# A change to a kernel

A Trainium2 kernel in Tile for eight cores. Each change is traced through the code before it is run; then its result is given, and at the end why.

## The inputs

From the reference program:

~~~python
D_MODEL = 1024
BATCH = 1
SEQ = 512
DEPTH = 2
MIX_WIDTH = D_MODEL
CONV_WIDTH = MIX_WIDTH // 2
CONV_GROUPS = 8
CONV_K = 3
RET_HEADS = 4
RET_WIDTH = MIX_WIDTH - CONV_WIDTH
RET_HEAD_DIM = RET_WIDTH // RET_HEADS
CHUNK = 128
D_FF = 4 * D_MODEL
ROPE_BASE = 10000.0
EPS = 1e-6
N_MOD = 6
IN_SIZES = (CONV_WIDTH, CONV_WIDTH, CONV_WIDTH, RET_WIDTH, RET_WIDTH, RET_WIDTH, RET_WIDTH)
IN_COLS = sum(IN_SIZES)
IN_SPLITS = [int(s) for s in np.cumsum(IN_SIZES)[:-1]]
kernel_name = "hybrid_shortconv_retention_adaln_trunk"
_drawn_inputs = setup_float32
def setup_float32(seed: int = 0) -> dict:
    key = jax.random.key(0)
    ks = jax.random.split(key, 14)
    f32 = jnp.float32
    x = jax.random.normal(ks[0], (BATCH, SEQ, D_MODEL), f32)
    c = jax.random.normal(ks[1], (BATCH, D_MODEL), f32)
    norm1_g = 1.0 + 0.05 * jax.random.normal(ks[2], (DEPTH, D_MODEL), f32)
    w_in = jax.random.normal(ks[3], (DEPTH, D_MODEL, IN_COLS), f32) * D_MODEL ** -0.5
    conv_w = jax.random.normal(ks[4], (DEPTH, CONV_K, CONV_WIDTH), f32) * CONV_K ** -0.5
    ret_norm_g = 1.0 + 0.05 * jax.random.normal(ks[5], (DEPTH, RET_WIDTH), f32)
    w_out = jax.random.normal(ks[6], (DEPTH, MIX_WIDTH, D_MODEL), f32) * MIX_WIDTH ** -0.5
    norm2_g = 1.0 + 0.05 * jax.random.normal(ks[7], (DEPTH, D_MODEL), f32)
    w_up = jax.random.normal(ks[8], (DEPTH, D_MODEL, D_FF), f32) * D_MODEL ** -0.5
    w_down = jax.random.normal(ks[9], (DEPTH, D_FF, D_MODEL), f32) * D_FF ** -0.5
    w_ada = jax.random.normal(ks[10], (DEPTH, D_MODEL, N_MOD * D_MODEL), f32) * (0.5 * D_MODEL ** -0.5)
    b_ada = 0.02 * jax.random.normal(ks[11], (DEPTH, N_MOD * D_MODEL), f32)
    final_g = 1.0 + 0.05 * jax.random.normal(ks[12], (D_MODEL,), f32)
    return {"x": x, "c": c, "norm1_g": norm1_g, "w_in": w_in, "conv_w": conv_w,
            "ret_norm_g": ret_norm_g, "w_out": w_out, "norm2_g": norm2_g,
            "w_up": w_up, "w_down": w_down, "w_ada": w_ada, "b_ada": b_ada,
            "final_g": final_g}
def setup_float32(seed=0):
    import zlib
    import numpy as np
    out = dict(_drawn_inputs(seed))
    spreads = {}
    factors = {'ret_norm_g': 5.365}
    for name, (base, spread) in spreads.items():
        noise = np.random.default_rng([zlib.crc32(name.encode()), seed]).standard_normal(out[name].shape)
        drawn = base * np.exp(spread * noise) if base else spread * noise
        out[name] = __import__('jax').numpy.asarray(drawn.astype(out[name].dtype))
    for name, factor in factors.items():
        out[name] = (out[name] * factor).astype(out[name].dtype)
    return out
def setup_inputs():
    return {k: jnp.asarray(v).astype(jnp.bfloat16) for k, v in setup_float32(0).items()}
~~~

## The kernel

This version passes the check below. Parts that the changes do not touch are left out, as marked.

~~~python
import math
import numpy as np
import concourse.bass as bass
from concourse import mybir
BF = mybir.dt.bfloat16
F32 = mybir.dt.float32
ALU = mybir.AluOpType
ACT = mybir.ActivationFunctionType
P = 128
MM = 0.068
D = 1024
# ... lines 12 to 18 stand in the diff
MIX = 0.3
CONV_ON_POOL = ()
PACE = (21.0, 0.9)
CORES = ("core_a", "core_b", "hbm")
def input_shard_spec():
    return {
        "x": (None, None, CORES),
        "norm1_g": (None, CORES),
        "norm2_g": (None, CORES),
        "final_g": (CORES,),
        "ret_norm_g": (None, CORES[1:]),
        "conv_w": (None, None, CORES[1:]),
        "w_out": (None, None, CORES),
# ... lines 32 to 34 left out
def _tables():
# ... lines 36 to 45 left out
    const = np.concatenate([np.eye(P), rot, cos, sin], 1).astype(ml_dtypes.bfloat16)
# ... lines 47 to 63 left out
        self.idx, self.eng, self.dur, self.fn, self.deps, self.prio, self.alloc = idx, eng, dur, fn, deps, prio, alloc
        self.start = self.end = None
        self.at = prio
        self.link = None
class Plan:
# ... lines 69 to 71 left out
        self.slots = {}
    def slot(self, tag):
        rec = {"tag": tag, "readers": []}
        return rec
    def add(self, eng, dur, fn, deps, prio, alloc=None, reads=()):
# ... lines 77 to 89 left out
    def order(self, nbufs):
# ... lines 91 to 127 left out
        while left:
            best = None
            for e, lst in todo.items():
# ... lines 131 to 145 left out
                if pick is not None and (best is None or pick[2] < best[2]):
                    best = (e, pick[1], pick[2])
            e, t, st = best
            t.start, t.end = st, st + t.dur
            now[e] = t.end if e != "CLOCK" else 0.0
            if t.link is not None:
                sent.append(t)
            if t.alloc is not None:
                users[t.alloc["tag"]].append(t.alloc)
# ... lines 155 to 159 left out
def kernel(tc, ins, outs):
# ... lines 161 to 164 left out
    const_d = nc.inline_tensor(const_np, name="tab_const")
    dec_d = nc.inline_tensor(dec_np, name="tab_dec")
    x, w_in = ins["x"], ins["w_in"]
    from contextlib import ExitStack
    es = ExitStack()
    with es:
        res = es.enter_context(tc.sbuf_pool(name="res", bufs=1))
        wk = es.enter_context(tc.sbuf_pool(name="wk", bufs=3))
        pp = es.enter_context(tc.psum_pool(name="pp", bufs=8))
        def R(shape, dt, name, tag=None):
            return res.tile(shape, dt, name=name, tag=tag or name)
        def W(shape, dt, tag):
            return wk.tile(shape, dt, name=tag, tag=tag, bufs=BUFS.get(tag, 2))
        def PS(tag, name):
            return pp.tile([P, 512], F32, name=name, tag=tag, bufs=NBUFS[tag])
        def PSB(tag, name):
            return pp.tile([P, 1024], BF, name=name, tag=tag, bufs=NBUFS[tag])
        nc.scalar.preload_act_table_set("natural_log_exp_and_others")
# ... lines 183 to 188 stand in the diff
        nc.vector.memset(onesm[:], 1.0 / 128.0)
        epst = R([P, 1], F32, "epst")
        nc.vector.memset(epst[:], EPS)
        stat = R([P, 16 * P], BF, "stat")
        nc.vector.memset(stat[:], 0.0)
        zrow = R([P, 1280], BF, "zrow")
        nc.gpsimd.memset(zrow[:], 0.0)
        bpad = R([P, 4, P], BF, "bpad")
        nc.vector.memset(bpad[:], 0.0)
        pbuf = [R([P, 2 + T], BF, f"pbuf{l}") for l in range(2)]
        for l in range(2):
            nc.vector.memset(pbuf[l][:, 0:2], 0.0)
        const = R([P, 1280], BF, "const")
        ident = const[:, 0:128]
        rotm = const[:, 128:256]
        cosT = const[:, 256:768]
        sinT = const[:, 768:1280]
# ... lines 206 to 213 stand in the diff
        wup = [R([P, 8, 512], BF, "wup0"), None]
        wdn = [R([P, 4, D], BF, "wdn0"), None]
        wa2 = R([P, 8, 768], BF, "wa2", tag="wa2")
        mb = R([P, 8, 4], F32, "mb")
        mc = R([P, 8, 6], F32, "mc")
        yall = [[R([P, 8, P], BF, f"yall{l}_{c}") for c in range(NC)] for l in range(2)]
        h2all = [[R([P, 8, P], BF, f"h2all{l}_{c}") for c in range(NC)] for l in range(2)]
        rs = [[R([P, 8, P], BF, f"rs{l}_{c}") for c in range(NC)] for l in range(2)]
# ... lines 222 to 228 stand in the diff
        VT = R([P, 16], F32, "VT")
        own = {}
        st = {}
        plan = Plan()
        free_sems = []
        own_cols = bass.ds(pid * 128, P)
        loads = []
        pace = [0.0, 0.0]
        last_pe = [None]
# ... lines 238 to 246 stand in the diff
                prev = insts[len(loads) - flight[0]]
                inner = fn
                def fn():
                    inst = inner()
                    tc.add_manual_dep(inst.ins, prev[0].ins.name, gate_info, reason="bounds the loads in flight")
                    return inst
            box = [None]
            insts.append(box)
            if pace[1]:
                pace[0] += pace[1]
                gate = plan.add("CLOCK", 0.0, None, [], pace[0])
                deps = (*deps, gate)
                plain = fn
                def fn():
                    inst = plain()
                    if last_pe[0] is not None:
                        tc.add_manual_dep(inst.ins, last_pe[0].ins.name, gate_info, reason="paces the weight loads")
                    return inst
            final = fn
            def fn():
                box[0] = final()
            q = plan.add("SP", 0.46, fn, deps, 0)
            t = plan.add("DMA", dur, None, [(q, 0.7)], 0)
            loads.append(t)
            return (t, 1.0)
        def dma(dst, src):
            return lambda: nc.sync.dma_start(out=dst(), in_=src)
        L = {}
        wa_v = ins["w_ada"][0].rearrange("(k p) (m c) -> p k m c", p=P, m=6)
        def load_a(dur, fn, lag=0.8):
            q = plan.add("ACT", 0.4, fn, [], -200)
            return (plan.add("DMA", dur, None, [(q, lag)], 0), 1.0)
# ... lines 279 to 295 stand in the diff
            for q in range(n):
# ... lines 297 to 302 stand in the diff
        load_win(0, 2, 2)
        load(0.01, dma(lambda: zrow[0:1, 0:512], ins["b_ada"][0:1, bass.ds(pid * 512 + 2048, 512)]))
        load(0.01, dma(lambda: zrow[0:1, 512:1280], ins["b_ada"][1:2, bass.ds(pid * 768, 768)]))
# ... lines 306 to 313 stand in the diff
        def load_wdn(l, deps=()):
            for k in range(4):
                for hh in range(2):
                    L["wdn", l] = load(0.4, dma(lambda k=k, hh=hh: wdn[l][:, k, 512 * hh:512 * hh + 512], ins["w_down"][l][k * P:(k + 1) * P, 512 * hh:512 * hh + 512]), deps)
        load_wout(0)
        for k in range(0, 8, 2):
            L["wup", 0] = load(0.79, dma(lambda k=k: wup[0][:, k:k + 2, :], ins["w_up"][0][k * P:(k + 2) * P, :].rearrange("(k p) c -> p k c", p=P)))
        flight[0] = 5
        pace[0], pace[1] = PACE
        load_wdn(0)
        for k in range(8):
            L["wa2"] = load(0.6, dma(lambda k=k: wa2[:, k, :], ins["w_ada"][1][k * P:(k + 1) * P, bass.ds(pid * 768, 768)]))
        def bcast(dst, src, pat, dur, deps, prio, kind="repeat"):
# ... lines 327 to 333 stand in the diff
            b.link = t
            return (t, 0.25)
        AG = "R p f -> S p R f"
        PE, DVE, ACTE = "PE", "DVE", "ACT"
        add = plan.add
        act = nc.scalar.activation
        vec = nc.vector
        def mm(o, lhsT, rhs, start, stop):
            last_pe[0] = nc.tensor.matmul(o, lhsT, rhs, start=start, stop=stop)
        sidx = [0]
        def stats(key, src, dep, prio, tag="misc"):
# ... lines 345 to 347 left out
            def f_sq():
                d["sq"] = W([P, P], BF, "sq")
                act(d["sq"][:], src(), ACT.Square)
            t1 = add(ACTE, 0.2, f_sq, dep, prio)
            rec = plan.slot(tag)
            def f_mm():
                d["ps"] = PS(tag, "pst")
                mm(d["ps"][:, 0:P], ones[:], d["sq"][:], True, True)
            t2 = add(PE, MM, f_mm, [t1], prio, alloc=rec)
            def f_row():
                d["row"] = W([1, P], BF, "row")
                act(d["row"][:], d["ps"][0:1, 0:P], ACT.Copy)
            t3 = add(ACTE, 0.16, f_row, [t2], prio, reads=[rec])
            r = bcast(lambda: stat[0:8, i * P:(i + 1) * P], lambda: d["row"][:], "R p f -> S (R p) f", 0.01, [t3], prio)
            st["stat", key] = (i, r, t1)
            return t1
        def ln_ms(key, prio, tag="misc"):
            i, r, _ = st["stat", key]
            d = {}
            rec = plan.slot(tag)
            def f_mm():
                d["ps"] = PS(tag, "pss")
                mm(d["ps"][:, 0:P], ones[:], stat[:, i * P:(i + 1) * P], True, True)
            t1 = add(PE, MM, f_mm, [r], prio, alloc=rec)
# ... lines 372 to 374 left out
            t2 = add(ACTE, 0.25, f_ln, [t1], prio, reads=[rec])
            return d, t2
        def expo(d, name, dt, scale, dep, prio):
            def fn():
# ... lines 379 to 381 left out
        def rcol(key, prio, tag="misc"):
# ... lines 383 to 388 left out
            t1 = add(PE, 0.05, f_mm, [r], prio, alloc=rec)
# ... lines 390 to 393 left out
            t2 = add(ACTE, 0.5, f_a, [t1], prio, reads=[rec])
            return d, t2
        d0 = {}
        rx = plan.slot("misc")
        def f():
            d0["px"] = PSB("misc", "px")
            for c in range(NC):
                nc.tensor.transpose(d0["px"][:, c * P:(c + 1) * P], xo[:, c, :], ident)
        t_px = add(PE, 0.45, f, [L["xo"], L["const0"]], 0, alloc=rx)
        rc_ = plan.slot("misc")
        def f():
            d0["pc"] = PSB("misc", "pc")
            nc.tensor.transpose(d0["pc"][:, 0:8], crow[:], ident[0:8, 0:8])
        t_pc = add(PE, 0.12, f, [L["crow"], L["const0"]], 0, alloc=rc_)
        ce = R([P, 8], F32, "ce")
        cact = R([P, 8], BF, "cact")
        def f():
            act(ce[:], d0["pc"][:, 0:8], ACT.Exp, scale=-1.0)
            act(ce[:], ce[:], ACT.Ln, bias=1.0)
            act(ce[:], ce[:], ACT.Exp, scale=-1.0)
        t_ce = add(ACTE, 0.6, f, [t_pc], 0, reads=[rc_])
        t_cact = add(DVE, 0.1, lambda: vec.tensor_tensor(out=cact[:], in0=d0["pc"][:, 0:8], in1=ce[:], op=ALU.mult), [t_ce], 0, reads=[rc_])
# ... lines 416 to 421 left out
        def xview(sl):
            v = d0["px"][:, 0:512].rearrange("p (n q) -> p q n", n=NC)
            return v[:, sl.start // NC:sl.stop // NC, :]
        def q4(ap):
            return ap.rearrange("p (q n) -> p q n", n=NC)
        for g, sl in enumerate(groups):
            t_sq.append(add(ACTE, 0.2 + 0.14 * g, lambda sl=sl: act(q4(sq0[:, sl]), xview(sl), ACT.Square), [t_px, *t_sq], 0.05 + 0.05 * g, reads=[rx]))
        t_xres = add(DVE, 0.6, lambda: vec.tensor_copy(q4(xres[:].rearrange("p c t -> p (c t)")), xview(slice(0, 512))), [t_px, *t_sq], 0.5, reads=[rx])
        for g, sl in enumerate(groups):
# ... lines 431 to 433 left out
            rec = plan.slot("ff")
            def f(sl=sl, dd=dd):
                dd["ps"] = PS("ff", "ps0")
                mm(dd["ps"][:, sl], ones[:], sq0[:, sl], True, True)
            t = add(PE, n_ / 1200.0, f, [t_sq[g], t_r0.get("p")], q, alloc=rec)
            t_r0["p"] = t
            t = add(ACTE, 0.06 + n_ / 1200.0, lambda sl=sl, dd=dd: act(row0[:, sl], dd["ps"][0:1, sl], ACT.Copy), [t, t_r0.get("r")], q, reads=[rec])
            t_r0["r"] = t
            got = bcast(lambda sl=sl: stat[0:8, sl], lambda sl=sl: row0[:, sl], "R p f -> S (R p) f", 0.02, [t], q)
            rec2 = plan.slot("ff")
            def f(sl=sl, dd=dd):
                dd["ps1"] = PS("ff", "ps1")
                mm(dd["ps1"][:, sl], ones[:], stat[:, sl], True, True)
            t = add(PE, n_ / 1200.0, f, [got], q, alloc=rec2)
            t_ps1 = t
            t = add(ACTE, 0.1 + n_ / 1000.0, lambda sl=sl, dd=dd: act(ln0[:, sl], dd["ps1"][:, sl], ACT.Ln, bias=epst[:, 0:1], scale=1.0 / D), [t, t_r0.get(0)], q, reads=[rec2])
            t_r0[g] = add(ACTE, 0.1 + n_ / 1000.0, lambda sl=sl: act(ln0[:, sl], ln0[:, sl], ACT.Exp, scale=-0.5), [t], q)
        sidx[0] = 4
        rw = plan.slot("in")
        def f():
            warm = PS("in", "warm")
            for k in range(7):
                mm(warm[:], stat[:, 512:640], stat[:, 512:1024], True, True)
        add(PE, 3.0, f, [t_ps1], 50, alloc=rw)
# ... lines 458 to 486 stand in the diff
            def f(c=c, d=d):
                rr = ln0[:, c * P:(c + 1) * P]
                vec.scalar_tensor_tensor(out=rr, in0=xres[:, c, :], scalar=a1[:], in1=rr, op0=ALU.mult, op1=ALU.mult)
                d["hs"] = W([P, P], BF, "hs")
                vec.tensor_scalar(out=d["hs"][:], in0=rr, scalar1=vs[:, 2:3], scalar2=None, op0=ALU.add)
            t = add(DVE, 0.55, f, [t_r0[min(c, 1)], t_a1, t_xres], c + 2)
            rcv["h1", 0, c] = bcast(lambda c=c: h1[0][c][:], lambda d=d: d["hs"][:], AG, 0.73, [t], c + 2)
        def gemv(dst, wt, nt, boff, name, wdep, prio):
            d = {}
            rec = plan.slot("misc")
            prev = t_cact
            for m in range(nt):
                def f(m=m):
# ... lines 500 to 502 left out
                    for k in range(8):
                        mm(ps[:, m:m + 1], wt[:, k, m * P:(m + 1) * P], cact[:, k:k + 1], k == 0, False)
                    mm(ps[:, m:m + 1], zrow[:, boff + m * P:boff + (m + 1) * P], ones[:, 0:1], False, True)
                prev = add(PE, 0.3, f, [prev, wdep], prio, alloc=rec if m == 0 else None)
            def f():
                d["src"] = R([P, nt], F32, "src_" + name)
                vec.tensor_copy(d["src"][:], d["ps"][:, 0:nt])
            t = add(DVE, 0.07, f, [prev], prio, reads=[rec])
            return bcast(dst, lambda: d["src"][:], AG, 0.06, [t], prio), prev
        def bias_cols(tiles, sh, name, deps, prio):
# ... lines 513 to 515 left out
            t = add(DVE, 0.07, lambda: vec.tensor_copy(shb[:], sh()), deps, prio)
            rec = plan.slot("misc")
            for m in range(4):
                def f(m=m):
                    if m == 0:
                        d["ps"] = PS("misc", "psb")
                    for k in range(8):
                        mm(d["ps"][:, m:m + 1], tiles()[m][:, k, :], shb[:, k:k + 1], k == 0, k == 7)
                t = add(PE, 0.22, f, [t], prio, alloc=rec if m == 0 else None)
            t = add(DVE, 0.07, lambda: vec.tensor_copy(bc[:], d["ps"][:, 0:4]), [t], prio, reads=[rec])
            return bc, t
        def bias_row(tiles, sh, name, deps, prio):
            bc, t = bias_cols(tiles, sh, name, deps, prio)
# ... lines 529 to 531 left out
            rec2 = plan.slot("misc")
            def f():
                d["pt"] = PSB("misc", "pbt")
                for m in range(4):
                    nc.tensor.transpose(d["pt"][:, m * P:(m + 1) * P], bpad[:, m, :], ident)
            t = add(PE, 0.28, f, [t], prio, alloc=rec2)
            t = add(ACTE, 0.5, lambda: act(br[:].rearrange("p m c -> p (m c)"), d["pt"][:, 0:512], ACT.Copy), [t], prio, reads=[rec2])
            return br, t
        def pick(full, n, name):
            o = R([P, n], F32, name)
            def f():
                vec.tensor_copy(o[:].rearrange("p (m o) -> p m o", o=1), full[:].rearrange("p r m -> p (r m)").rearrange("p (m j) -> p m j", j=8)[:, :, bass.ds(pid_v, 1)])
# ... lines 544 to 548 left out
        r_mb, t_gb = gemv(lambda: mb[:], wa1, 4, 0, "mb", L["wa1"], 11)
        ob, fpick = pick(mb, 4, "own_b")
        a2_0 = R([P, 1], F32, "a2_0")
        t_ob = add(DVE, 0.1, fpick, [r_mb], 11)
        t_mb = add(DVE, 0.1, lambda: vec.scalar_tensor_tensor(out=a2_0[:], in0=ob[:, 2:3], scalar=1.0, in1=VT[:, 2:3], op0=ALU.add, op1=ALU.mult), [t_ob, t_vt], 11)
        own["g1", 0], own["g2", 0], own["a2", 0] = ob[:, 0:1], ob[:, 3:4], a2_0[:]
        own["bup", 0] = bias_cols(lambda: up_tiles(0), lambda: mb[:].rearrange("p r m -> p (r m)")[:, 8:16], "up0", [r_mb, L["wup", 0]], 15)
        P_C = 22
# ... lines 557 to 563 stand in the diff
            first = [True]
            for q in range(4):
                def f(q=q):
                    if q == 0:
                        alloc_win1(m)
                    return nc.sync.dma_start(out=win[1][m][:, 2 * q:2 * q + 2, :], in_=w_in[1][2 * q * P:(2 * q + 2) * P, bass.ds(offs[m], P)].rearrange("(k p) c -> p k c", p=P))
                L["win", 1, m] = load(0.37, f, [t_pa])
        for m in (2, 0, 1, 3):
            load_win1(m)
        load_wout(1)
        for k in range(8):
            def f(k=k):
                if k == 0:
                    wup[1] = R([P, 8, 768], BF, "wup1", tag="wa2")[:, :, 0:512]
                return nc.sync.dma_start(out=wup[1][:, k, :], in_=ins["w_up"][1][k * P:(k + 1) * P, :])
            L["wup", 1] = load(0.4, f, [L_gc])
        for k in range(4):
            for hh in range(2):
                def f(k=k, hh=hh):
                    if k == 0 and hh == 0:
                        alloc_wdn1()
                    return nc.sync.dma_start(out=wdn[1][:, k, 512 * hh:512 * hh + 512], in_=ins["w_down"][1][k * P:(k + 1) * P, 512 * hh:512 * hh + 512])
                L["wdn", 1] = load(0.4, f, [t_gb])
        oc, fpick = pick(mc, 6, "own_c")
        ac = R([P, 2], F32, "a_1")
        t_oc = add(DVE, 0.1, fpick, [r_mc], P_C)
        def f():
            vec.scalar_tensor_tensor(out=ac[:, 0:1], in0=oc[:, 1:2], scalar=1.0, in1=VT[:, 1:2], op0=ALU.add, op1=ALU.mult)
            vec.scalar_tensor_tensor(out=ac[:, 1:2], in0=oc[:, 4:5], scalar=1.0, in1=VT[:, 3:4], op0=ALU.add, op1=ALU.mult)
        t_mc = add(DVE, 0.2, f, [t_oc, t_vt], P_C)
        own["g1", 1], own["g2", 1] = oc[:, 2:3], oc[:, 5:6]
        own["a1", 1], own["a2", 1] = ac[:, 0:1], ac[:, 1:2]
        t_mod = [t_mb, t_mc]
        own["bin"] = bias_row(lambda: win[1], lambda: mc[:].rearrange("p r m -> p (r m)")[:, 0:8], "in1", [r_mc, L["win", 1, 2], L["win", 1, 0], L["win", 1, 1], L["win", 1, 3]], P_C + 3)
        own["bup", 1] = bias_cols(lambda: up_tiles(1), lambda: mc[:].rearrange("p r m -> p (r m)")[:, 24:32], "up1", [r_mc, L["wup", 1]], P_C + 12)
        rowt = R([P, 2, P], F32, "rowt")
        dg = R([P, 2, P], BF, "dg")
        def f():
            vec.tensor_scalar(out=dg[:, 0, :], in0=ident, scalar1=own["g2", 1], scalar2=None, op0=ALU.mult)
            vec.tensor_scalar(out=dg[:, 1, :], in0=ident, scalar1=VT[:, 4:5], scalar2=None, op0=ALU.mult)
        t = add(DVE, 0.3, f, [t_mc, t_vt], P_C + 20)
        rr_ = plan.slot("misc")
        def f():
            d0["prow"] = PS("misc", "prow")
            mm(d0["prow"][:, 0:256], ones[:], dg[:].rearrange("p a b -> p (a b)"), True, True)
# ... lines 609 to 613 left out
        def IN(l, c):
# ... lines 615 to 620 left out
            got = rcv["h1", l, c]
# ... lines 622 to 630 left out
            def f():
                d["pvg"] = PS("in", "pvg")
                for k in range(8):
                    mm(d["pvg"][:, 128:256], win[l][3][:, k, :], h[:, k, :], k == 0, lo and k == 7)
            t = add(PE, 8 * MM, f, [got, L["win", l, 3]], p + 0.1, alloc=rg)
            def f():
                for k in range(8):
                    mm(d["pvg"][:, 0:128], h[:, k, :], win[l][2][:, k, :], k == 0 and lo, lo and k == 7)
            tv = add(PE, 8 * MM, f, [got, t, L["win", l, 2]], p + 0.2)
            if lo:
                def f():
                    d["qk"] = W([P, 2, P], BF, "qk")
                    act(d["qk"][:].rearrange("p a b -> p (a b)"), d["pqk"][:, 0:256], ACT.Copy)
                d["t_qk"] = add(ACTE, 0.27, f, [tq], p + 0.3, reads=[rq])
                def f():
                    d["g"] = W([P, P], BF, "gt")
                    act(d["g"][:], d["pvg"][:, 128:256], ACT.Copy)
# ... lines 648 to 655 left out
                def f():
                    for m in range(2):
                        mm(d["pqk"][:, m * P:(m + 1) * P], br[:, m, :], dl["rms"][:], False, m == 1)
                tq = add(PE, 2 * MM, f, [tq, t_rms, t_br], p + 0.15)
                def f():
                    mm(d["pvg"][:, 128:256], br[:, 3, :], dl["rms"][:], False, False)
                    mm(d["pvg"][:, 0:128], dl["rms"][:], br[:, 2, :], False, True)
                tv = add(PE, 2 * MM, f, [tv, t_rms, t_br], p + 0.25)
                def f():
                    d["qk"] = W([P, 2, P], BF, "qk")
                    vec.tensor_tensor(out=d["qk"][:], in0=d["pqk"][:, 0:256].rearrange("p (a b) -> p a b", a=2), in1=dl["r"][:].unsqueeze(1).to_broadcast([P, 2, P]), op=ALU.mult)
                d["t_qk"] = add(DVE, 0.34, f, [tq, t_r], p + 0.3, reads=[rq])
                def f():
                    d["g"] = W([P, P], BF, "gt")
                    vec.tensor_tensor(out=d["g"][:], in0=d["pvg"][:, 128:256], in1=dl["r"][:], op=ALU.mult)
# ... lines 671 to 677 left out
            def f():
                vv[l][c] = R([P, P], BF, f"v{l}_{c}")
                act(vv[l][c][:], d["vr"][:], ACT.Identity, scale=-128.0, bias=d["vm"][:, 0:1])
            done["v", l, c] = add(ACTE, 0.2, f, [t], p + 1)
        def RA(l, c):
# ... lines 683 to 685 left out
            def f():
                d["t1"] = W([P, 2, P], BF, "t1")
                vec.tensor_tensor(out=d["t1"][:], in0=d["qk"][:], in1=cosT[:, c * P:(c + 1) * P].unsqueeze(1).to_broadcast([P, 2, P]), op=ALU.mult)
            t1 = add(DVE, 0.2, f, [d["t_qk"], L["tab"]], p)
            def f():
                d["t2"] = W([P, 2, P], BF, "t2")
                vec.tensor_tensor(out=d["t2"][:], in0=d["qk"][:], in1=sinT[:, c * P:(c + 1) * P].unsqueeze(1).to_broadcast([P, 2, P]), op=ALU.mult)
            t2 = add(DVE, 0.2, f, [d["t_qk"], L["tab"]], p)
            rr = plan.slot("misc")
            def f():
                d["prot"] = PS("misc", "prot")
                mm(d["prot"][:, 0:256], ident, d["t1"][:].rearrange("p a b -> p (a b)"), True, False)
                mm(d["prot"][:, 0:256], rotm, d["t2"][:].rearrange("p a b -> p (a b)"), False, True)
            t = add(PE, 4 * MM, f, [t1, t2], p, alloc=rr)
            def f():
                kr[l][c] = R([P, 2, P], BF, f"qkr{l}_{c}")
                act(kr[l][c][:].rearrange("p a b -> p (a b)"), d["prot"][:, 0:256], ACT.Copy)
# ... lines 703 to 706 left out
            def f():
                d["psc"] = PS("misc", "psc")
                for j in range(c + 1):
                    mm(d["psc"][:, j * P:(j + 1) * P], kr[l][j][:, 1, :], kr[l][c][:, 0, :], True, True)
            t = add(PE, (c + 1) * MM, f, [done["k", l, j] for j in range(c + 1)], p + 0.3, alloc=rsc)
            def f():
                d["sT"] = W([P, 512], BF, "sT")
                vec.tensor_tensor(out=d["sT"][:, 0:n], in0=d["psc"][:, 0:n], in1=dec[:, 512 - n:512], op=ALU.mult)
            t = add(DVE, 0.07 + 0.133 * (c + 1), f, [t, L["dec"]], p + 0.3, reads=[rsc])
            def f():
                d["pr"] = PS("pr", "pr")
                for j in range(c + 1):
                    mm(d["pr"][:, 256:384], vv[l][j][:], d["sT"][:, j * P:(j + 1) * P], j == 0, j == c)
            t_o = add(PE, (c + 1) * MM, f, [t] + [done["v", l, j] for j in range(c + 1)], p + 0.5, alloc=rp)
            def f():
                d["osq"] = W([P, P], BF, "osq")
                act(d["osq"][:], d["pr"][:, 256:384], ACT.Square)
            t = add(ACTE, 0.16, f, [t_o], p + 0.5, reads=[rp])
            t_var = add(PE, MM, lambda: mm(d["pr"][:, 384:512], onesm[:], d["osq"][:], True, True), [t], p + 0.6)
            def f():
                d["rstd"] = W([P, P], F32, "rstd")
                act(d["rstd"][:], d["pr"][:, 384:512], ACT.Ln, bias=epst[:, 0:1])
            t = add(ACTE, 0.25, f, [t_var], p + 0.6, reads=[rp])
            t_rstd = add(ACTE, 0.2, lambda: act(d["rstd"][:], d["rstd"][:], ACT.Exp, scale=-0.5), [t], p + 0.6)
            def f():
                d["e"] = W([P, P], F32, "ge")
                act(d["e"][:], d["g"][:], ACT.Exp, scale=-1.0)
# ... lines 734 to 736 left out
            def f():
                d["G1"] = W([P, P], BF, "G1")
                vec.scalar_tensor_tensor(out=d["G1"][:], in0=d["g"][:], scalar=VT[:, 5 + l:6 + l], in1=d["e"][:], op0=ALU.mult, op1=ALU.mult)
            t_g1 = add(DVE, 0.26, f, [t, t_vt], p + 0.4)
# ... lines 741 to 743 left out
            t = add(eng, cost[0], lambda: ce_.tensor_tensor(out=pb[:, 2 + c * P:2 + (c + 1) * P], in0=d["qk"][:, 0, :], in1=d["qk"][:, 1, :], op=ALU.mult), [d["t_qk"]], p + 0.45)
            done["pb", l, c] = t
            def f():
                d["cv"] = W([P, P], BF, "cv")
                ce_.tensor_scalar(out=d["cv"][:], in0=pb[:, c * P:c * P + P], scalar1=VT[:, w0:w0 + 1], scalar2=None, op0=ALU.mult)
            t = add(eng, cost[1], f, [t, t_vt, done.get(("pb", l, c - 1))], p + 0.45)
            for kk in (1, 2):
                t = add(eng, cost[2], lambda kk=kk: ce_.scalar_tensor_tensor(out=d["cv"][:], in0=pb[:, c * P + kk:c * P + kk + P], scalar=VT[:, w0 + kk:w0 + kk + 1], in1=d["cv"][:], op0=ALU.mult, op1=ALU.add), [t], p + 0.45)
            def f():
                d["G2"] = W([P, P], BF, "G2")
                vec.tensor_tensor(out=d["G2"][:], in0=d["g"][:], in1=d["cv"][:], op=ALU.mult)
            t_g2 = add(DVE, 0.135, f, [t, d["t_g"]], p + 0.45)
            def f():
                d["tmp"] = W([P, P], F32, "otmp")
                vec.tensor_tensor(out=d["tmp"][:], in0=d["pr"][:, 256:384], in1=d["G1"][:], op=ALU.mult)
            t = add(DVE, 0.2, f, [t_o, t_g1], p + 0.6, reads=[rp])
            t = add(DVE, 0.2, lambda: vec.tensor_tensor(out=d["tmp"][:], in0=d["tmp"][:], in1=d["rstd"][:], op=ALU.mult), [t, t_rstd], p + 0.6)
            def f():
# ... lines 762 to 768 stand in the diff
                d["hs"] = W([P, P], BF, "hs")
                vec.tensor_scalar(out=d["hs"][:], in0=xres[:, c, :], scalar1=scale, scalar2=None, op0=ALU.mult)
            t2 = add(DVE, 0.2, f, [t, *deps], p)
            r = bcast(dst, lambda: d["hs"][:], AG, 0.73, [t2], p)
            stats((key, l, c), lambda: xres[:, c, :], [t], p)
            return r, t2
        def OUT(l, c):
            p = prio_of(l, c, 3)
            d = {}
            rec = plan.slot("misc")
            def f():
                d["po"] = PS("misc", "pout")
                for k in range(8):
                    mm(d["po"][:, 0:P], wout[l][:, k, :], yall[l][c][:, k, :], k == 0, k == 7)
            t = add(PE, 8 * MM, f, [rcv["y", l, c], L["wout", l]], p, alloc=rec)
            t = add(DVE, 0.26, lambda: vec.scalar_tensor_tensor(out=xres[:, c, :], in0=d["po"][:, 0:P], scalar=own["g1", l], in1=xres[:, c, :], op0=ALU.mult, op1=ALU.add), [t, t_mod[l], done.get(("x", c))], p, reads=[rec])
            done["x", c] = t
            if l == 1:
                def f():
                    d["xb"] = W([P, P], BF, "xb")
                    act(d["xb"][:], xres[:, c, :], ACT.Copy)
                t2 = add(ACTE, 0.2, f, [t], p + 8)
                rx2 = plan.slot("misc")
                def f():
                    d["px"] = PSB("misc", "pxt")
                    nc.tensor.transpose(d["px"][:, 0:P], d["xb"][:], ident)
                t2 = add(PE, MM, f, [t2], p + 8, alloc=rx2)
                def f():
                    st["xt", c] = R([P, P], F32, f"xt{c}")
                    act(st["xt", c][:], d["px"][:, 0:P], ACT.Copy)
                done["xt", c] = add(ACTE, 0.16, f, [t2], p + 8, reads=[rx2])
            rcv["h2", l, c], _ = send_x(l, c, "s2", own["a2", l], lambda: h2all[l][c][:], t, [], p)
# ... lines 801 to 820 left out
                def f(hh=hh, sl=sl):
                    if hh == 0:
                        d["z"] = W([P, 4, P], BF, "uz")
                    vec.tensor_tensor(out=d["z"][:, 2 * hh:2 * hh + 2, :], in0=d["pu"][:, sl].rearrange("p (a b) -> p a b", a=2), in1=dl["r"][:].unsqueeze(1).to_broadcast([P, 2, P]), op=ALU.mult)
# ... lines 825 to 827 left out
                    def f(m=m):
                        if m == 0:
                            d["u"] = W([P, 512], BF, "u")
                        act(d["u"][:, m * P:(m + 1) * P], d["z"][:, m, :], ACT.Relu, bias=bc[:, m:m + 1])
                    tb.append(add(ACTE, 0.2, f, [ta, t_bc], p))
                def f(hh=hh, sl=sl):
                    if hh == 0:
                        d["u2"] = W([P, 512], BF, "u2")
                    vec.tensor_tensor(out=d["u2"][:, sl], in0=d["u"][:, sl], in1=d["u"][:, sl], op=ALU.mult)
                d["t_u"].append(add(DVE, 0.2, f, tb, p))
        def DN(l, c):
# ... lines 839 to 841 left out
            for part, ms in enumerate(((0, 1, 2, 3), (4, 5), (6, 7))):
# ... lines 843 to 853 left out
                def f(part=part, ms=ms):
# ... lines 855 to 857 left out
                    src = d["pd", part][:, 0:len(ms) * P]
# ... lines 859 to 870 left out
            def f():
                d["s1"] = W([P, 4, P], BF, "s1")
                vec.tensor_tensor(out=d["s1"][:], in0=r[:, 0:4, :], in1=r[:, 4:8, :], op=ALU.add)
            t = add(DVE, 0.34, f, [rcv["rs", l, c]], p)
            def f():
                d["s2"] = W([P, 2, P], F32, "s2")
                vec.tensor_tensor(out=d["s2"][:], in0=d["s1"][:, 0:2, :], in1=d["s1"][:, 2:4, :], op=ALU.add)
            t = add(DVE, 0.25, f, [t], p)
            def f():
                d["s3"] = W([P, P], F32, "s3")
                vec.tensor_tensor(out=d["s3"][:], in0=d["s2"][:, 0, :], in1=d["s2"][:, 1, :], op=ALU.add)
# ... lines 882 to 885 left out
        def LAST(c, d, r, p):
            rec = plan.slot("misc")
            n_, got = 8, rcv["rs", 1, c]
            if c < NC - 1:
                def f():
                    d["s1"] = W([P, 4, P], BF, "s1")
                    vec.tensor_tensor(out=d["s1"][:], in0=r[:, 0:4, :], in1=r[:, 4:8, :], op=ALU.add)
                got = add(DVE, 0.34, f, [got], p)
                n_ = 4
            def f():
                d["pz"] = PS("misc", "pz")
                src = r if n_ == 8 else d["s1"]
                for k in range(n_):
                    mm(d["pz"][:, 0:P], src[:, k, :], ident, k == 0, k == n_ - 1)
            t = add(PE, n_ * MM, f, [got], p, alloc=rec)
            def f():
                d["z"] = W([P, P], F32, "z")
                vec.tensor_tensor(out=d["z"][:], in0=d["pz"][:, 0:P], in1=rowt[:, 0, :], op=ALU.mult)
            t = add(DVE, 0.2, f, [t, own["rowt"]], p, reads=[rec])
            t = add(DVE, 0.2, lambda: vec.tensor_tensor(out=d["z"][:], in0=d["z"][:], in1=st["xt", c][:], op=ALU.add), [t, done["xt", c]], p)
            def f():
                d["zs"] = W([P, P], BF, "zs")
                d["ss"] = W([P, 1], F32, "ss")
                act(d["zs"][:], d["z"][:], ACT.Square, accum_out=d["ss"][:])
            ts = add(ACTE, 0.3, f, [t], p)
            def f():
                d["xg"] = W([P, P], BF, "xg")
                vec.tensor_tensor(out=d["xg"][:], in0=d["z"][:], in1=rowt[:, 1, :], op=ALU.mult)
            tg = add(DVE, 0.2, f, [t, own["rowt"]], p)
            got = bcast(lambda: fin[c][:], lambda: d["xg"][:], AG, 0.73, [tg], p)
            gots = bcast(lambda: ssall[c][:], lambda: d["ss"][:], AG, 0.02, [ts], p)
            def f():
                d["rc"] = W([P, 1], F32, "rcf")
                vec.tensor_reduce(out=d["rc"][:], in_=ssall[c][:].rearrange("p r o -> p (r o)"), axis=mybir.AxisListType.X, op=ALU.add)
            t = add(DVE, 0.08, f, [gots], p)
            def f():
                act(d["rc"][:], d["rc"][:], ACT.Ln, bias=epst[:, 0:1], scale=1.0 / D)
                act(d["rc"][:], d["rc"][:], ACT.Exp, scale=-0.5)
            t = add(ACTE, 0.4, f, [t], p)
            ot = fin[c][:].rearrange("p r f -> p (r f)")
            t1 = add(DVE, 0.36, lambda: vec.tensor_scalar(out=ot[:, 0:768], in0=ot[:, 0:768], scalar1=d["rc"][:, 0:1], scalar2=None, op0=ALU.mult), [got, t], p)
            t2 = add(ACTE, 0.4, lambda: act(ot[:, 768:1024], ot[:, 768:1024], ACT.Copy, scale=d["rc"][:, 0:1]), [got, t], p)
            add("SP", 0.46, lambda: nc.sync.dma_start(out=out[0, c * P:(c + 1) * P, :], in_=ot), [t1, t2], p)
        for l in range(2):
            for stage in (IN, RA, OUT, UP, DN, RS):
# ... lines 931 to 937 stand in the diff
            with tc.manual_schedule():
                for t in tasks:
                    if t.fn is not None:
                        t.fn()
~~~

## The check

Each version is built for the chip and then run in the instruction-level simulator with its race detector on. The run must end, and the outputs must be finite and agree with the reference within bounds. A version can fail by a data race, a semaphore race, a deadlock, NaN or inf, wrong values, a read of memory that it has not written, or a refusal by the build. The simulator fills memory that was never written with NaN and refuses most reads of bytes that still belong to an earlier tile. Tile gives a tile its slot at its first write; tiles of one tag take their slots in the order in which the code first writes them, while other ready work may be reordered; a deadlock over slots is found when the kernel is built.

## Change 1, to the kernel above

~~~diff
--- before.py
+++ after.py
@@ -12,7 +12,7 @@
 T = 512
 NC = 4
 EPS = 1e-6
-BUFS = {"hs": 4, "y": 4, "r": 3, "sq": 4, "row": 4, "rms": 3, "ln": 3, "rc": 4, "gt": 4, "qk": 4, "G1": 4, "cv": 3, "G2": 4, "ge": 4, "xb": 4, "t1": 3, "t2": 3, "vr": 3, "vm": 4, "sT": 3, "osq": 3, "otmp": 3, "orstd": 3}
+BUFS = {"hs": 4, "y": 4, "r": 3, "sq": 4, "row": 4, "rms": 4, "ln": 3, "rc": 4, "gt": 4, "qk": 4, "G1": 4, "cv": 3, "G2": 4, "ge": 4, "xb": 4, "t1": 3, "t2": 3, "vr": 3, "vm": 4, "sT": 3, "osq": 3, "otmp": 3, "orstd": 3}
 NBUFS = {"in": 2, "pr": 1, "ff": 3, "misc": 2}
 BASE = (10.0, 40.0)
 STEP = 7.0
@@ -183,6 +183,7 @@
         pid = nc.sync.partition_id()
         hi = nc.s_assert_within(pid >> 2, 0, 1, skip_runtime_bounds_check_because="a core index below 8 shifted right by 2 is 0 or 1")
         pid_v = nc.vector.partition_id()
+        pid_a = nc.scalar.partition_id()
         ones = R([P, P], BF, "ones")
         nc.vector.memset(ones[:], 1.0)
         onesm = R([P, P], BF, "onesm")
@@ -206,8 +207,10 @@
         crow = R([8, P], BF, "crow")
         xo = R([P, NC, P], BF, "xo")
         V2 = R([32, P], BF, "V2")
+        V3 = R([32, P], BF, "V3")
         dec = R([P, 514], BF, "dec")
-        was = [R([P, 8, P], BF, f"was{m}", tag=f"xw{m}") for m in range(2)]
+        was = R([P, 8, 256], BF, "was", tag="xw")
+        mz = R([P, 8, 2], F32, "mz")
         win = [[R([P, 8, P], BF, f"win0_{m}") for m in range(4)], [None] * 4]
         wa1 = R([P, 8, 512], BF, "wa1", tag="wa1")
         wout = [R([P, 8, P], BF, f"wout{l}") for l in range(2)]
@@ -222,7 +225,7 @@
         h1 = [[R([P, 8, P], BF, f"h1_{l}_{c}") for c in range(NC)] for l in range(2)]
         fin = [R([P, 8, P], BF, f"fin{c}") for c in range(NC)]
         ssall = [R([P, 8, 1], F32, f"ssall{c}") for c in range(NC)]
-        shared = [mb[:], mc[:], stat[:]] + [t[:] for t in ssall]
+        shared = [mz[:], mb[:], mc[:], stat[:]] + [t[:] for t in ssall]
         for group in (*yall, *h2all, *rs, *h1, fin):
             shared += [t[:] for t in group]
         xres = R([P, NC, P], F32, "xres")
@@ -238,9 +241,9 @@
         insts = []
         gate_info = mybir.DependencyInfo(mybir.DependencyClass.Sync, mybir.DependencyReason.DATA)
         flight = [4]
-        def load(dur, fn, deps=()):
-            if dur < 0.1:
-                q = plan.add("SP", 0.46, fn, deps, 0)
+        def load(dur, fn, deps=(), tiny=False):
+            if dur < 0.1 or tiny:
+                q = plan.add("SP", 0.4, fn, deps, 0)
                 return (plan.add("DMA", dur, None, [(q, 0.7)], 0), 1.0)
             if len(loads) >= flight[0]:
                 deps = (*deps, (loads[-flight[0]], 1.0))
@@ -279,17 +282,12 @@
         def dma_a(dst, src):
             return lambda: nc.scalar.dma_start(out=dst(), in_=src)
         L["xo"] = load(0.37, dma(lambda: xo[:], x[0].rearrange("(p n) d -> p n d", n=NC)))
-        L["const0"] = load_a(0.18, dma_a(lambda: const[:, 0:256], const_d[:, 0:256]))
-        L["crow"] = load_a(0.02, dma_a(lambda: crow[:], ins["c"][0].rearrange("(k p) -> k p", p=P)))
-        load_a(0.01, dma_a(lambda: V2[0:2, :], ins["norm1_g"][:, :]))
-        load_a(0.01, dma_a(lambda: V2[2:4, :], ins["norm2_g"][:, :]))
-        load_a(0.01, dma_a(lambda: V2[4:5, :], ins["final_g"][:].rearrange("(o p) -> o p", o=1)))
-        load_a(0.01, dma_a(lambda: V2[5:7, :], ins["ret_norm_g"][:, :]))
-        L["v2"] = load_a(0.01, dma_a(lambda: V2[7:13, :], ins["conv_w"][:, :, :].rearrange("l k p -> (l k) p")))
-        for m in (1, 0):
-            for q in range(2):
-                L["was", m] = load(0.73, dma(lambda m=m, q=q: was[m][:, 4 * q:4 * q + 4, :], wa_v[:, 4 * q:4 * q + 4, m, own_cols]))
-        L["v0"] = load(0.01, dma(lambda: V2[13:15, :], ins["b_ada"][0].rearrange("(m c) -> m c", m=6)[0:2, own_cols]))
+        for q in range(2):
+            L["was"] = load_a(0.73, dma_a(lambda q=q: was[:, 4 * q:4 * q + 4, :], ins["w_ada"][0][4 * q * P:(4 * q + 4) * P, bass.ds(pid_a * 256, 256)].rearrange("(k p) c -> p k c", p=P)), 0.95 if q else 1.9)
+        L["v0"] = load_a(0.01, dma_a(lambda: V2[2:4, :], ins["b_ada"][0].rearrange("(m c) -> m c", c=P)[bass.ds(pid_a * 2, 2), :]))
+        L["const0"] = load(0.18, dma(lambda: const[:, 0:256], const_d[:, 0:256]), tiny=True)
+        L["crow"] = load(0.02, dma(lambda: crow[:], ins["c"][0].rearrange("(k p) -> k p", p=P)))
+        L["v2"] = load(0.01, dma(lambda: V2[0:2, :], ins["norm1_g"][:, :]))
         offs = [pid * 128 + 512 + hi * 512, pid * 128 + 1024 + hi * 512, pid * 128 + 2048, pid * 128 + hi * 2560]
         def load_win(l, m, n, deps=()):
             s_ = 8 // n
@@ -297,6 +295,10 @@
                 L["win", l, m] = load(1.46 / n, dma(lambda q=q: win[l][m][:, q * s_:(q + 1) * s_, :], w_in[l][q * s_ * P:(q + 1) * s_ * P, bass.ds(offs[m], P)].rearrange("(k p) c -> p k c", p=P)), deps)
         load_win(0, 0, 2)
         load_win(0, 1, 2)
+        load(0.01, dma(lambda: V3[0:2, :], ins["norm2_g"][:, :]))
+        load(0.01, dma(lambda: V3[2:3, :], ins["final_g"][:].rearrange("(o p) -> o p", o=1)))
+        load(0.01, dma(lambda: V3[3:5, :], ins["ret_norm_g"][:, :]))
+        L["v3"] = load(0.01, dma(lambda: V3[5:11, :], ins["conv_w"][:, :, :].rearrange("l k p -> (l k) p")))
         L["tab"] = load(0.79, dma(lambda: const[:, 256:1280], const_d[:, 256:1280]))
         load_win(0, 3, 2)
         L["dec"] = L["vs"] = load(0.4, dma(lambda: dec[:], dec_d[bass.ds(pid, 1)].rearrange("o p b -> p (o b)")))
@@ -306,8 +308,8 @@
         for k in range(0, 8, 2):
             L["wa1"] = load(0.79, dma(lambda k=k: wa1[:, k:k + 2, :], ins["w_ada"][0][k * P:(k + 2) * P, bass.ds(pid * 512 + 2048, 512)].rearrange("(k p) c -> p k c", p=P)))
         def load_wout(l):
-            for q in range(4):
-                L["wout", l] = load(0.36, dma(lambda q=q: wout[l][:, 2 * q:2 * q + 2, :], ins["w_out"][l][2 * q * P:(2 * q + 2) * P, :].rearrange("(k p) c -> p k c", p=P)))
+            for q in range(2):
+                L["wout", l] = load(0.37, dma(lambda q=q: wout[l][:, 4 * q:4 * q + 4, :], ins["w_out"][l].rearrange("(p k) c -> p k c", k=8)[:, 4 * q:4 * q + 4, :]))
         def load_wup(l):
             for k in range(8):
                 L["wup", l] = load(0.4, dma(lambda k=k: wup[l][:, k, :], ins["w_up"][l][k * P:(k + 1) * P, :]))
@@ -327,7 +329,7 @@
             def fn():
                 sem = free_sems.pop(0)
                 d = dst()
-                inc = own["cc"].remote_dma_broadcast_einops(d, src(), remote_sem=sem, **{kind: pat})
+                inc = own["cc"].remote_dma_broadcast_einops(d, src(), remote_sem=sem, **{kind: pat}, **({"sizes": {"t": 8}} if " t " in pat else {}))
                 own["cc"].wait_inc(sem, inc, acquire=[d])
             b = plan.add("POOL", 0.08, fn, deps, prio)
             t = plan.add("DMA", dur, None, [(b, 0.33)], prio)
@@ -458,29 +460,36 @@
         ra = plan.slot("misc")
         def f():
             d0["pa"] = PS("misc", "pa")
-            for m in (1, 0):
+            for m in range(2):
                 for k in range(8):
-                    mm(d0["pa"][:, m:m + 1], was[m][:, k, :], cact[:, k:k + 1], k == 0, k == 7)
-        t_pa = add(PE, 0.45, f, [t_cact, L["was", 0], L["was", 1]], 0.2, alloc=ra)
+                    mm(d0["pa"][:, m:m + 1], was[:, k, m * P:(m + 1) * P], cact[:, k:k + 1], k == 0, k == 7)
+        t_pa = add(PE, 0.45, f, [t_cact, L["was"]], -3, alloc=ra)
         rv = plan.slot("in")
         def f():
             d0["pv"] = PSB("in", "pv")
-            nc.tensor.transpose(d0["pv"][:, 0:15], V2[0:15, :], ident[0:15, 0:15])
-        t_pv = add(PE, 0.1, f, [L["v0"], L["v2"], L["const0"], t_pa], 0.1, alloc=rv)
-        vs = R([P, 4], F32, "vs")
+            nc.tensor.transpose(d0["pv"][:, 0:4], V2[0:4, :], ident[0:4, 0:4])
+        t_pv = add(PE, 0.1, f, [L["v0"], L["v2"], L["const0"]], -3, alloc=rv)
+        vs = R([P, 6], F32, "vs")
         a1 = R([P, 1], F32, "a1_0")
-        def f():
-            vec.tensor_copy(vs[:, 0:2], d0["pv"][:, 13:15])
-            vec.tensor_tensor(out=vs[:, 2:4], in0=d0["pa"][:, 0:2], in1=vs[:, 0:2], op=ALU.add)
-            vec.tensor_copy(VT[:, 0:13], d0["pv"][:, 0:13])
-            vec.scalar_tensor_tensor(out=a1[:], in0=vs[:, 3:4], scalar=1.0, in1=d0["pv"][:, 0:1], op0=ALU.add, op1=ALU.mult)
-        t_a1 = add(DVE, 0.4, f, [t_pa, t_pv], 0.1, reads=[ra, rv])
+        t_vc = add(DVE, 0.15, lambda: (vec.tensor_copy(vs[:, 4:6], d0["pv"][:, 2:4]), vec.tensor_copy(VT[:, 0:2], d0["pv"][:, 0:2])), [t_pv], -3, reads=[rv])
+        t = add(DVE, 0.07, lambda: vec.tensor_tensor(out=vs[:, 0:2], in0=d0["pa"][:, 0:2], in1=vs[:, 4:6], op=ALU.add), [t_pa, t_vc], -3, reads=[ra])
+        got = bcast(lambda: mz[:], lambda: vs[:, 0:2], "R p f -> S p R f", 0.02, [t], -3)
+        def f():
+            vec.tensor_copy(vs[:, 2:4].rearrange("p (m o) -> p m o", o=1), mz[:].rearrange("p r m -> p (r m)").rearrange("p (m j) -> p m j", j=8)[:, :, bass.ds(pid_v, 1)])
+            vec.scalar_tensor_tensor(out=a1[:], in0=vs[:, 3:4], scalar=1.0, in1=VT[:, 0:1], op0=ALU.add, op1=ALU.mult)
+        t_a1 = add(DVE, 0.25, f, [got, t_vc], -3)
+        rv3 = plan.slot("in")
+        def f():
+            d0["pv3"] = PSB("in", "pv3")
+            nc.tensor.transpose(d0["pv3"][:, 0:11], V3[0:11, :], ident[0:11, 0:11])
+        t_pv3 = add(PE, 0.1, f, [L["v3"], L["const0"], t_pa], 1, alloc=rv3)
+        t_v3 = add(DVE, 0.07, lambda: vec.tensor_copy(VT[:, 2:13], d0["pv3"][:, 0:11]), [t_pv3], 3, reads=[rv3])
         role = R([P, 2], F32, "role")
         def f():
             vec.tensor_copy(role[:], dec[:, 512:514])
             vec.tensor_scalar(out=VT[:, 5:7], in0=VT[:, 5:7], scalar1=role[:, 0:1], scalar2=None, op0=ALU.mult)
             vec.tensor_scalar(out=VT[:, 7:13], in0=VT[:, 7:13], scalar1=role[:, 1:2], scalar2=None, op0=ALU.mult)
-        t_vt = add(DVE, 0.35, f, [t_a1, L["vs"]], 3)
+        t_vt = add(DVE, 0.35, f, [t_a1, t_v3, L["vs"]], 3)
         rcv = {}
         for c in range(NC):
             d = {}
@@ -557,7 +566,12 @@
         r_mc, t_gc = gemv(lambda: mc[:], wa2, 6, 512, "mc", L["wa2"], P_C)
         L_gc = t_gc
         def alloc_win1(m):
-            win[1][m] = R([P, 8, P], BF, f"win1_{m}", tag=f"xw{m}")
+            if m < 2:
+                if win[1][0] is None:
+                    pair = R([P, 2, 8, P], BF, "win1_01", tag="xw")
+                    win[1][0], win[1][1] = pair[:, 0], pair[:, 1]
+            else:
+                win[1][m] = R([P, 8, P], BF, f"win1_{m}")
         def alloc_wdn1():
             wdn[1] = R([P, 4, D], BF, "wdn1", tag="wa1")
         def load_win1(m):
@@ -762,7 +776,7 @@
                 d["y"] = W([P, P], BF, "y")
                 vec.tensor_tensor(out=d["y"][:], in0=d["tmp"][:], in1=d["G2"][:], op=ALU.add)
             t = add(DVE, 0.2, f, [t, t_g2], p + 0.6)
-            rcv["y", l, c] = bcast(lambda: yall[l][c][:], lambda: d["y"][:], AG, 0.73, [t], p + 0.6)
+            rcv["y", l, c] = bcast(lambda: yall[l][c][:], lambda: d["y"][:], "R (q t) f -> S (R q) t f", 0.73, [t], p + 0.6)
         def send_x(l, c, key, scale, dst, t, deps, p):
             d = {}
             def f():
@@ -931,7 +945,7 @@
                 for c in range(NC):
                     stage(l, c)
         tasks = plan.order(NBUFS)
-        nsem = 2 + 9 * NC + 2 + 4 * NC
+        nsem = 3 + 9 * NC + 2 + 4 * NC
         with tc.collective(replica_groups=G, shared_outs=shared, sems=nsem) as cc:
             own["cc"] = cc
             free_sems.extend(cc.sems)
~~~

### Trace

1. The hunks in order.
 - `BUFS["rms"]` goes from 3 to 4.
 - `pid_a`, a core id on the scalar engine, is new.
 - `V3` [32,128] and `mz` [P,8,2] F32 are new. `was` becomes one [P,8,256] tile under tag `xw`.
 - `mz` joins `shared`.
 - `load` gains `tiny`.
 - The first loads move: `was` and two `b_ada` rows to the scalar queue, `const0`, `crow` and norm1 to the sync queue.
 - `norm2_g`, `final_g`, `ret_norm_g` and `conv_w` go into `V3`.
 - `load_wout` uses `(p k) c` and two loads.
 - `bcast` passes `sizes` for patterns holding ` t `.
 - `pa`, `pv`, `pv3`, `vs`, `VT` and `a1` are rewritten around one more broadcast.
 - `alloc_win1` makes a pair under `xw`.
 - The `y` broadcast pattern changes. `nsem` rises by one.

2. `was`: does each core fetch columns that are later put together in the right order? Core r reads columns 256r to 256r+255 of `w_ada[0]`: core 0 takes 0–255, core 4 takes 1024–1279, core 7 takes 1792–2047. Together they are the first 2048 columns, the two modulations the old code took as m = 0 and m = 1. `mm(d0["pa"][:, m:m + 1], was[:, k, m * P:(m + 1) * P], ...)` gives global 128-column block j = 2r+m. Row k*128+p of the weight sits at partition p, slot k, and `cact` column k holds the same 128 entries of `c`. Trip q=0 fills slots 0–3 and q=1 fills 4–7, so all eight are written.

3. The bias: `b_ada[0]` viewed as rows of 128 has 48 rows, and `bass.ds(pid_a * 2, 2)` takes rows 2r and 2r+1, at most 14 and 15. These are the same blocks j. `pid_a` comes from `nc.scalar.partition_id()` and is used only in `nc.scalar.dma_start`, so the register belongs to the issuing engine.

4. `V2[0:4]`: who writes it before the transpose? Rows 0–1 come from `norm1_g` (`v2`), rows 2–3 from `v0`; `t_pv` lists both and `const0`. The output is `pv[:, 0:4]`, four bf16 columns, whole 4-byte pairs. `t_vc` copies columns 2:4 to `vs[:, 4:6]` and 0:2 to `VT[:, 0:2]`, with `reads=[rv]`. Nothing unwritten is read here.

5. `V3`: rows 0–1 norm2, 2 final, 3–4 ret_norm, 5–10 conv, eleven rows, and `V3[0:11]` is transposed. `t_pv3` names only the last of the four loads. All four are tiny, have no deps, share priority 0 and are added in order; Tile also tracks each write into the tile. Eleven is an odd count, and the Trainium skill's PSUM page says a 2-byte transpose then zeroes the half-word after the last element. That is column 11, while the copy reads 0:11. The columns land at VT 2–3, 4, 5–6 and 7–12, which the later code uses: `VT[:, 2:3]`, `VT[:, 4:5]`, `VT[:, 5 + l:6 + l]`. `t_vt` scales 5:13 in place and now lists `t_v3`.

6. `mz`: does the shift come back in `vs[:, 2:3]` and the scale in `vs[:, 3:4]`? The pattern "R p f -> S p R f" puts rank R's two columns at `mz[:, R, 0:2]`, flat index 2R+m = j. Splitting as `(m j)` with j=8 gives m=0 for blocks 0–7 (shift) and m=1 for 8–15 (scale). With `pid_v` = 3, blocks 3 and 11 are picked: columns 384–511 of shift and scale, the old `own_cols`. Output and input are both [P,2,1]. The eight ranks write all 16 columns, so no byte of `mz` stays unwritten. `a1` then uses `vs[:, 3:4]` and `VT[:, 0:1]`, both written.

7. Could the read of `mz` come before peers' data? `own["cc"].wait_inc(sem, inc, acquire=[d])` takes `mz` as acquired, and `t_a1` has `got` in its deps. The tile is in `shared`. Each broadcast pops one semaphore; one broadcast was added and `nsem` went from 2+ to 3+, so the list does not run dry and no semaphore serves twice. The `vs` source (columns 0:2) is never written again; the later write goes to 2:4.

8. PSUM slots: `pc` and `px` hold the two `misc` slots; `pa` needs one back; `t_cact` releases `pc`'s, and `t_pa` depends on `t_cact`. `pa` is released by the add with `reads=[ra]`. In tag `in`, `pv`'s only reader is `t_vc`, `pv3`'s is `t_v3`, and neither waits on a later `in` tile. In `pa`, the m=1 group opens after m=0 has finished; clearing bits leaves the data of column 0. No cycle follows.

9. `xw`: `was` takes 8*256*2 = 4096 bytes per partition, the pair 2*8*128*2 = 4096. Trips of `load_win1` go m = 2, 0, 1, 3. For m=2, q=0 a tile of its own is made. For m=0, q=0 `win[1][0] is None`, so the pair is made and both entries set. For m=1 the test is false and `win[1][1]` already names `pair[:, 1]`, [P,8,P]. For m=3 a tile of its own again. Could the pair overwrite `was` early? Each load has `[t_pa]` as dep, and the slot is released after `was`'s last reader, `t_pa`. `t_pa` needs the scalar-queue loads and `crow`, which is early on the sync queue, so the sync queue is not stuck behind itself. `win[l][m][:, k, :]` on the view gives [P,P], as before.

10. Load gating: `const0` with `tiny=True` returns before `insts.append` and `loads.append`, so both lists stay the same length and `insts[len(loads) - flight[0]]` stays in step. `load_a` already takes `lag` as third parameter.

11. `w_out` against `y`. `load_wout` puts row 8p+k at partition p, slot k. The broadcast "R (q t) f -> S (R q) t f" with t=8 sends rank R's partition 8q+t to partition 16R+q, slot t. Rank R's feature index is 128R+8q+t = 8(16R+q)+t, exactly row 8p+k with p=16R+q, k=t. Checks: R=0, partition 0 goes to (0,0); R=3, partition 77 (q=9, t=5) goes to (57,5), row 461 = 3*128+77; R=7, partition 127 goes to (127,7), row 1023. Only `OUT` reads `yall` among the printed lines, and it pairs `wout[l][:, k, :]` with `yall[l][c][:, k, :]`.

12. Is ` t ` found only there? "(R q) t f" holds it; the other two printed patterns, "S p R f" and "S (R p) f", do not. So `sizes` is passed for `y` alone.

13. Does the source's `(q t)` step partitions in a later dim? The DMA page warns that such an SBUF side mis-addresses. The source order q, t, f is the tile's own p, f order, so it can be written as 128 partitions by 128 elements, and each destination run of 128 elements lies in one partition (16 partitions, 8 slots). A legal form exists; which form `remote_dma_broadcast_einops` emits is not in the printed lines. This stays the largest risk.

14. `rms` with four slots adds one small tile; `V3`, `mz` and `vs` add a few hundred bytes. The total cannot be formed from the printed lines, and the growth is small.

15. Weighing: no fault was found on the printed lines. The riskiest new access is the partition-splitting `y` broadcast into `yall`; the index identity in step 11, set by `rearrange("(p k) c -> p k c", k=8)`, closes its values. The new shared `mz` is closed by `wait_inc(sem, inc, acquire=[d])` and `nsem = 3 + ...`. The forecast is a pass, with wrong values as the lesser possibility through the broadcast's addressing.

Verdict before the run: it passes the check (chance of passing: 82 in 100).

### Result

The version passed the check.

## Why change 1 passed

A near version deadlocked:

~~~text
concourse.bass_interp.DeadlockException: Deadlock detected!
Tile rms_1525 (needed by I-1526, InstActivation from kernel.py::382) is waiting for a slot of tag 'rms' (without tag= or offset=, a tile's tag is its name) of pool 'wk' (bufs=3); all of that tag's slots are held by rms_1389, rms_1437, rms_1455.
If the tiles on a line above must be live at the same time, raise bufs= for their tag or give some of them another tag.
Core 0, ins I-1527, InstActivation from kernel.py::547 deadlocked waiting for instruction I-1526, InstActivation from kernel.py::382 to start in instruction I-1527
[cut]
~~~

From that version to this one:

~~~diff
--- before.py
+++ after.py
@@ -13,5 +13,5 @@
 NC = 4
 EPS = 1e-6
-BUFS = {"hs": 4, "y": 4, "r": 3, "sq": 4, "row": 4, "rms": 3, "ln": 3, "rc": 4, "gt": 4, "qk": 4, "G1": 4, "cv": 3, "G2": 4, "ge": 4, "xb": 4, "t1": 3, "t2": 3, "vr": 3, "vm": 4, "sT": 3, "osq": 3, "otmp": 3, "orstd": 3}
+BUFS = {"hs": 4, "y": 4, "r": 3, "sq": 4, "row": 4, "rms": 4, "ln": 3, "rc": 4, "gt": 4, "qk": 4, "G1": 4, "cv": 3, "G2": 4, "ge": 4, "xb": 4, "t1": 3, "t2": 3, "vr": 3, "vm": 4, "sT": 3, "osq": 3, "otmp": 3, "orstd": 3}
 NBUFS = {"in": 2, "pr": 1, "ff": 3, "misc": 2}
 BASE = (10.0, 40.0)
~~~

The easiest place to break was a slot tag, not an address. In layer 1, `mm(d["pqk"][:, m * P:(m + 1) * P], br[:, m, :], dl["rms"][:], False, m == 1)` and the `pvg` matmuls read each chunk's `rms` tile and also `br`, which `act(br[:].rearrange("p m c -> p (m c)"), d["pt"][:, 0:512], ACT.Copy)` writes on the Scalar engine.

The near version has `"rms": 3`, and its only differing line is `BUFS`. Its message shows the wait for the slot and what stands behind it, but not what holds the three tiles. I-1526 cannot start because rms_1525 waits for a slot held by rms_1389, rms_1437 and rms_1455. I-1527, a later Activation, waits behind I-1526. Counting the diff's line shifts, `kernel.py::547` is the `br` copy. The three holders are likely kept by matmuls that need `br`, so they can never be released.

The rule comes from the message and the account of Tile under "The check", with `tc.manual_schedule()` making each engine issue its instructions in the order written: an instruction ordered, on one engine, ahead of the one whose result lets the slots be freed must not need one of those slots. `"rms": 4` gives `NC` = 4 chunks a slot each, so the fourth can be written and `br` follows. That exactly four are live at once is likely; the allocating lines are left out.

On a chip. No chip run of this version is shown, and a pass in the simulator leaves that open.

The trace in hindsight. The pass was forecast without its deciding reason. Step 14 weighed "`rms` with four slots adds one small tile" only as space and never asked who holds the three slots. Step 8 looked for a cycle in PSUM tags alone; "No cycle follows" holds there, yet the one at stake lay in the SBUF tag `rms`. The recounts of 16 `mz` columns, 4096 bytes for `xw`, row 461 and `nsem` 3 agree with the code. Step 13 left open the form that `remote_dma_broadcast_einops` emits; the result settles that its addressing gives the right `yall` in the simulator. Step 14's space doubt is settled too, since the build found room.

To carry over. When a change reorders loads and instructions under `tc.manual_schedule()`, check for each small slot tag whether the in-order engine reaches the next tile's writer before the instruction whose result lets the held tiles be released; a raised `bufs=` count in such a diff marks the place to look.
